# A change to a kernel

A Trainium2 kernel in raw Bass. Each change is traced through the code before it is run; then its result is given, and at the end why.

## The inputs

From the reference program:

~~~python
D_MODEL = 1024
BATCH = 1
SEQ = 256
DEPTH = 2
HEAD_DIM = 64
N_HEADS_SB = 8
N_HEADS_RET = 8
N_HEADS_SWA = 16
N_KV_SWA = 4
WINDOW = 128
Q_BLOCK = 128
RET_CHUNK = 128
ROPE_THETA = 10000.0
N_GROUPS = 4
EXPERTS_PER_GROUP = 8
N_EXPERTS = N_GROUPS * EXPERTS_PER_GROUP
TOP_K_IN_GROUP = 2
D_EXPERT = 512
MOE_BLOCK = 256
EPS = 1e-6
W_SB = N_HEADS_SB * HEAD_DIM
W_RET = N_HEADS_RET * HEAD_DIM
IN_AB = 3 * W_SB + 4 * W_RET
OUT_AB = W_SB + W_RET
W_Q_SWA = N_HEADS_SWA * HEAD_DIM
W_KV_SWA = N_KV_SWA * HEAD_DIM
IN_C = W_Q_SWA + 2 * W_KV_SWA
N_EVEN = (DEPTH + 1) // 2
N_ODD = DEPTH // 2
kernel_name = 'hybrid_sb_retnet_swa_hmoe'
_drawn_inputs = setup_inputs
def setup_inputs(seed: int = 0) -> dict:
    key = jax.random.key(seed)
    ks = jax.random.split(key, 20)
    f32 = jnp.float32
    nrm = lambda k, shape, fan_in: jax.random.normal(k, shape, f32) * (fan_in ** -0.5)
    return {
        'x': jax.random.normal(ks[0], (BATCH, SEQ, D_MODEL), f32),
        'attn_norm_g': 1.0 + 0.02 * jax.random.normal(ks[1], (DEPTH, D_MODEL), f32),
        'ffn_norm_g': 1.0 + 0.02 * jax.random.normal(ks[2], (DEPTH, D_MODEL), f32),
        'w_in_ab': nrm(ks[3], (N_EVEN, D_MODEL, IN_AB), D_MODEL),
        'w_out_ab': nrm(ks[4], (N_EVEN, OUT_AB, D_MODEL), OUT_AB),
        'ret_gn_g': 1.0 + 0.02 * jax.random.normal(ks[5], (N_EVEN, W_RET), f32),
        'w_in_c': nrm(ks[6], (N_ODD, D_MODEL, IN_C), D_MODEL),
        'b_in_c': 0.02 * jax.random.normal(ks[7], (N_ODD, IN_C), f32),
        'sinks': 0.5 * jax.random.normal(ks[8], (N_ODD, N_HEADS_SWA), f32),
        'w_out_c': nrm(ks[9], (N_ODD, W_Q_SWA, D_MODEL), W_Q_SWA),
        'b_out_c': 0.02 * jax.random.normal(ks[10], (N_ODD, D_MODEL), f32),
        'w_group': nrm(ks[11], (DEPTH, D_MODEL, N_GROUPS), D_MODEL),
        'w_expert_router': nrm(ks[12], (DEPTH, D_MODEL, N_EXPERTS), D_MODEL),
        'w_gate': nrm(ks[13], (DEPTH, N_EXPERTS, D_MODEL, D_EXPERT), D_MODEL),
        'w_up': nrm(ks[14], (DEPTH, N_EXPERTS, D_MODEL, D_EXPERT), D_MODEL),
        'w_down': nrm(ks[15], (DEPTH, N_EXPERTS, D_EXPERT, D_MODEL), D_EXPERT),
        'final_norm_g': 1.0 + 0.02 * jax.random.normal(ks[16], (D_MODEL,), f32),
    }
def setup_inputs(seed=0):
    import zlib
    import numpy as np
    out = dict(_drawn_inputs(seed))
    spreads = {}
    factors = {'sinks': 4.896, 'final_norm_g': 2.864}
    for name, (base, spread) in spreads.items():
        noise = np.random.default_rng([zlib.crc32(name.encode()), seed]).standard_normal(out[name].shape)
        drawn = base * np.exp(spread * noise) if base else spread * noise
        out[name] = __import__('jax').numpy.asarray(drawn.astype(out[name].dtype))
    for name, factor in factors.items():
        out[name] = (out[name] * factor).astype(out[name].dtype)
    return out
~~~

## The kernel

This version passes the check below. Parts that the changes do not touch are left out, as marked.

~~~python
from contextlib import ExitStack
import numpy as np
import concourse.bass as bass
from concourse import mybir
F32 = mybir.dt.float32
I32 = mybir.dt.int32
ALU = mybir.AluOpType
ACT = mybir.ActivationFunctionType
AX_X = mybir.AxisListType.X
P = 128
D = 1024
S = 256
NB = S // P
KD = D // P
HD = 64
HALF = 512
DEPTH = 2
SB_HEADS = 8
SB_GROUPS = SB_HEADS // 2
RET_HEADS = 8
TRI = 384
AB_IN = 7
AB_UNITS = AB_IN + 2
SWA_HEADS = 16
KV_HEADS = 4
C_IN = 3
C_UNITS = C_IN + 2
C_COLS = [2 * HALF, 0, HALF]
C_CHUNKS = [0, 2, 4, 6, 1, 3, 5, 7]
C_LOW, C_HIGH = AB_UNITS + 1, AB_UNITS + 2
EXPERTS = 32
GROUPS = 4
PER_GROUP = EXPERTS // GROUPS
DE = 512
MH = DE // P
CAP = 32
QUAD = P // CAP
PASSES = S // CAP
QUADS = EXPERTS // QUAD
QUAD_UNITS = 3 * QUAD
ROUTER = GROUPS + EXPERTS
RING = 7
LOOP = 8
PARKED = 3
UNIT = 4096
SPARE = 4
HALF_UNIT = UNIT // 2
EARLY_LOADS = 1
EARLY_UPS = ({6: (0, 1)}, {4: (0, 2), 6: (1, 3)})
SECOND_QUAD = (1, 4)
PER_QUAD = 5
LOGIT_PITCH = 64
# ... lines 53 to 63 left out
def by_chunk(rows):
    return rows.reshape(-1, P, KD).transpose(1, 0, 2).reshape(P, -1)
def chunk_columns(w):
    return np.ascontiguousarray(w.reshape(D, P, KD).transpose(0, 2, 1).reshape(D, D))
def out_units_by_halves(w):
# ... lines 69 to 74 stand in the diff
    return np.ascontiguousarray(w.reshape(DEPTH, QUADS, QUAD, P, KD, DE).transpose(0, 1, 3, 4, 2, 5))
def column_units(w, cols):
    return np.ascontiguousarray(np.stack([w[:, c:c + HALF].reshape(P, KD, HALF) for c in cols]))
def rotary_columns(w):
    cols = np.arange(AB_IN * HALF)
    order = [[j + i for i in (0, 2, 1, 3)] for j in range(0, RET_HEADS, 4)]
    for u in (3, 4):
        unit = [u * HALF + h * HD + half * (HD // 2) + np.arange(HD // 2) for four in order for half in range(2) for h in four]
# ... lines 83 to 92 left out
    before = (p < c).astype(f32)
# ... lines 94 to 106 left out
    one, other = np.arange(PER_GROUP)[:, None], np.arange(PER_GROUP)[None, :]
    ahead_of = np.where(other < one, -LEAST, np.where(other > one, 0, BIG))
    row = np.concatenate([np.arange(1, CAP + 1), np.arange(FAR, FAR + CAP), ahead_of.reshape(-1)])
# ... lines 110 to 114 left out
def hybrid_trunk(nc, b_in_c, sinks, w_gate, w_up, w_down, xT, w_ab, w_c, wo_ab, wo_c, gain_table, early_table,
                 late_table, decay_table, rope_table, out):
    ctx = ExitStack()
    with ctx:
# ... lines 119 to 123 left out
        hT = sb("hT", [P, KD, S])
# ... lines 125 to 130 left out
        ones = sb("ones", [P, P])
# ... lines 132 to 146 left out
        def flat(v):
            return v.rearrange("p a b -> p (a b)")
# ... lines 149 to 210 left out
        pos[0] = UNIT
        pick, pick_w = carve(NB, P), carve(NB, P)
        e_h, e_hT = carve(DE), carve(MH, P)
        pick_wT = carve(S)
# ... lines 215 to 221 stand in the diff
        outT = squared
        spent = [0]
# ... lines 224 to 235 left out
        g_ahead = small(NB * GROUPS, GROUPS)
# ... lines 237 to 240 left out
        more = small(PASSES - 1)
# ... lines 242 to 248 left out
        ident, before, neg_from = spot["ident"], spot["before"], spot["neg_from"]
# ... lines 250 to 255 left out
        bank = [ctx.enter_context(nc.psum_tensor(f"bank{i}", [P, HALF], F32)) for i in range(8)]
# ... lines 257 to 266 left out
        squares = sem("squares")
        summed = sem("summed")
        dve_chunks = sem("dve_chunks")
# ... lines 270 to 293 left out
        moe = []
        for l in range(DEPTH):
# ... lines 296 to 298 left out
            m["landed"] = [sem(f"m{l}_landed{i}") for i in range(LOOP)]
            moe.append(m)
        out_v = out.rearrange("(p k) n -> p k n", k=KD)
        FIRST_CHUNKS = [slice(0, 2), slice(2, 4), slice(4, KD)]
        wo_c_v = wo_c.rearrange("(u c p) n -> u p c n", u=2, p=P)
        H_BANKS = [0, 1, 2, 3]
# ... lines 305 to 312 stand in the diff
            return t.rearrange("p (c n) -> p c n", c=4)
        def home(s):
            return ring[:, s, :] if s < RING else arena[:, spare(s - RING):spare(s - RING) + UNIT]
        def homes(s, n):
            return store[:, s * UNIT:(s + n) * UNIT]
        def slot_in(s):
# ... lines 319 to 324 stand in the diff
            if l == 0:
                return lambda c, k: slot_halves(s)[:, k // 4, c, k % 4 * P:(k % 4 + 1) * P]
            return lambda c, k: slot_out(s)[:, c, k * P:(k + 1) * P]
        LOOP_SLOTS = [[3, 4, 5, 6, RING + 3, 0, 1, 2]] * DEPTH
        PARK_SLOTS = [RING, RING + 1, RING + 2]
# ... lines 330 to 332 left out
        def ring_place(i, j):
            if i == 0:
                v, turns = (j if j < LOOP else j - PARKED), 0
            else:
                which, t = i
                v, turns = FIRST_RING + which * QUAD_UNITS + j, 3 * t
            return v % LOOP, v // LOOP + 1 + turns
        def singly(i):
            return i == 0 or isinstance(i[1], int) and i == (0, 0)
        def landing(i, j):
            if singly(i):
                return ring_place(i, j)
            if i[0] == 0 and j >= QUAD_UNITS - 2:
                return ring_place((0, 0), j)[0], i[1] + 3
            if i[0] == 0 and j in (QUAD + 2, QUAD + 3):
                return ring_place((0, 0), QUAD + 2)[0], i[1] + 2
            return ring_place(i, j - j % QUAD)
# ... lines 350 to 370 left out
        def chunk_of(banks, k):
            return bank[banks[k % 4]][:, (k // 4) * S:(k // 4 + 1) * S]
        SQUARES = [0, KD, 2 * KD, 2 * KD + KD // 2, 3 * KD + KD // 2]
        SCALED = SQUARES
# ... lines 375 to 381 stand in the diff
            return bank[(7, 4)[b] if high else 4 + b]
        SEVENS = (2, 5, 6, C_LOW, C_HIGH)
        SEVEN_BANKS = {2: (0, 1, 3), 5: (2, 3, 1), 6: (0, 1, 2), C_LOW: (2, 3, 4), C_HIGH: (0, 1, 2)}
        PRODUCTS, TURNS, KEPT = 6, 3, 3
        LO, HI = slice(0, S), slice(S, HALF)
        def x_quarter(l, b, high):
            chunks = slice(high, KD, 2) if l else slice(4 * high, 4 * high + 4)
# ... lines 389 to 391 left out
        def w_quarter(u, high, right):
            unit = slot_in(u % RING if u < AB_UNITS else c_slot(u - AB_UNITS))
# ... lines 394 to 399 left out
        def _(sp):
# ... lines 401 to 407 left out
            def load(l, quad, j, k):
                sp.dma_start(home(LOOP_SLOTS[l][k]), units(l, quad, j)).then_inc(moe[l]["landed"][k], 16)
            def first(l, j):
                load(l, 0, j, ring_place(0, j)[0])
            def part_of_up(l, j, lo, hi, last=False):
                k = ring_place(0, j)[0]
                sp.dma_start(home(LOOP_SLOTS[l][k])[:, lo:hi], units(l, 0, j)[:, lo:hi]).then_inc(
                    moe[l]["landed"][k] if last else early_up[EARLY_UPS[l][j][0]], 16)
            def park(l, n):
                sp.dma_start(home(PARK_SLOTS[n]), units(l, 0, 2 * QUAD + n)).then_inc(parked[n], 16)
            def experts(l):
# ... lines 419 to 422 left out
                sp.dma_start(flat(hT[:]), last_rows[:, 0:HALF_UNIT]).then_inc(m["low_landed"], 16)
                sp.wait_ge(m["low_used"], 1)
                sp.dma_start(home(LOOP_SLOTS[l][0])[:, 0:HALF_UNIT], last_rows[:, HALF_UNIT:UNIT]).then_inc(m["landed"][0], 16)
                sp.wait_ge(m["low_used"], 2)
                k = ring_place((0, 0), 0)[0]
                sp.dma_start(home(LOOP_SLOTS[l][k])[:, 0:HALF_UNIT], units(l, 1, 0)[:, 0:HALF_UNIT]).then_inc(early_up[1], 16)
                sp.wait_ge(m["used"], 1)
                sp.dma_start(home(LOOP_SLOTS[l][k])[:, HALF_UNIT:UNIT], units(l, 1, 0)[:, HALF_UNIT:UNIT]).then_inc(m["landed"][k], 16)
# ... lines 431 to 437 left out
                last = sp.value_load(rounds[0:1, l, 1:2], min_val=QUADS - 1, max_val=QUADS * PASSES - 1)
                half = sp.value_load(rounds[0:1, l, 3:4], min_val=QUADS // 2 - 1, max_val=QUADS * PASSES // 2 - 1)
                def last_units(quad, k):
                    src = units_of(l, quad, QUAD_UNITS - 2, 2)
                    sp.dma_start(home(LOOP_SLOTS[l][k]), src[:, 0:UNIT]).then_inc(m["landed"][k], 16)
                    for lo, landed in ((0, m["low_landed"]), (HALF_UNIT, m["landed"][k + 1])):
                        sp.dma_start(home(LOOP_SLOTS[l][k + 1])[:, lo:lo + HALF_UNIT],
                                     src[:, UNIT + lo:UNIT + lo + HALF_UNIT]).then_inc(landed, 16)
# ... lines 446 to 494 left out
            last = experts(0)
# ... lines 496 to 543 left out
            def link(op):
                steps[0] += 1
                op.then_inc(pool_step, 1)
                pool.wait_ge(pool_step, steps[0])
# ... lines 548 to 571 left out
            def experts(l):
                m = moe[l]
                def weighted(i):
                    pool.tensor_tensor(quad_rows(pick_w), quad_rows(pick), of_quad(gate_all, i % QUADS),
                                       ALU.mult).then_inc(m["pick_w"], 1)
                pool.wait_ge(once["gates"], l + 1)
                weighted(0)
                pool.wait_ge(once["rounds"], l + 1)
                n = pool.value_load(rounds[0:1, l, 0:1], min_val=QUADS, max_val=QUADS * PASSES)
                with pool.Fori(1, n) as i:
                    pool.wait_ge(m["pick"], i + 1)
                    pool.wait_ge(m["pickT"], i)
                    weighted(i)
# ... lines 585 to 603 left out
        def _(act):
            steps = [0]
            def link(op):
                steps[0] += 1
                op.then_inc(act_step, 1)
                act.wait_ge(act_step, steps[0])
# ... lines 610 to 647 left out
            def keep(u, dst, part):
                l = u // AB_UNITS
                b, cols = ((0, LO), (0, HI), (1, HI))[part]
# ... lines 651 to 699 left out
            for j in range(2):
                act.wait_ge(ab["ret_o"], 2 * j + 2)
                act.activation(flat(r_oT[:, 2 * j:2 * j + 2, :]), bank[4 + j][:], ACT.Copy).then_inc(ab["oT"], 1)
# ... lines 703 to 709 left out
            def experts(l):
# ... lines 711 to 715 left out
                act.activation(chunk_of(H_BANKS, KD - 1), hT[:, KD - 1, :], ACT.Copy).then_inc(h_put, 1)
                tokens_out(l)
                def silu(i, first=False):
                    act.wait_ge(m["used"], PER_QUAD * i + 2)
# ... lines 720 to 725 left out
                def copy_hidden(i):
                    act.wait_ge(m["h_turned"], i + 1)
                    act.activation(flat(e_hT), bank[6][:], ACT.Copy).then_inc(m["hT"], 1)
                def copy_high(i):
                    act.wait_ge(m["used"], PER_QUAD * i)
                    act.activation(flat(e_y[:, 4:8, :]), bank[5][:], ACT.Copy).then_inc(m["y_high"], 1)
                def copy_weights(i):
                    act.wait_ge(m["pickT"], i)
                    act.activation(pick_wT, bank[7][:, 0:S], ACT.Copy).then_inc(m["pickT_sb"], 1)
                def take_first(part):
                    chunks, at = FIRST_GATHERS[part]
                    act.wait_ge(m["gathered"], part + 1)
                    act.activation(flat(xeT[:, chunks[0]:chunks[-1] + 1, :]), bank[at][:, 0:P * len(chunks)],
                                   ACT.Copy).then_inc(m["xe_high"], 1)
                def take_high(i):
                    act.wait_ge(m["gathered"], 2 * i + 6)
                    act.activation(flat(xeT[:, 4:8, :]), bank[5][:], ACT.Copy).then_inc(m["xe_high"], 1)
# ... lines 743 to 757 left out
                last = act.value_load(rounds[0:1, l, 1:2], min_val=QUADS - 1, max_val=QUADS * PASSES - 1)
# ... lines 759 to 766 left out
                copy_weights(last)
                act.wait_ge(m["pickT"], n)
                for pair in range(2):
                    op = act.activation(flat(last_wT[:, 2 * pair:2 * pair + 2, :]), bank[4 + pair][:], ACT.Copy)
# ... lines 771 to 793 stand in the diff
                    op = act.activation(flat(dst[:, 2 * j:2 * j + 2, :]), bank[banks[j]][:], ACT.Copy, scale=scale)
                op.then_inc(signal, 1)
# ... lines 796 to 807 left out
            def copy_even(pair):
# ... lines 809 to 811 left out
                act.activation(c_pT[:, 0, :], bank[C_TURN_BANK][:, 0:TRI], ACT.Copy).then_inc(cc["pT_even"], 1)
            def attended(pair):
                act.wait_ge(cc["o"], pair + 1)
                act.activation(attT[:, pair, :], bank[C_VALUE_BANK][:, 0:S], ACT.Copy).then_inc(cc["att"], 1)
# ... lines 816 to 838 left out
                    turn_in(cc["q_turned"], 2, c_qT[1], (4, 5), -(HD ** -0.5), cc["q"])
            copy_even(SWA_HEADS // 2 - 1)
# ... lines 841 to 852 stand in the diff
                act.dma_start(out_v[:, j:KD:4, :], outT[:, j:KD:4, :]).then_inc(out_done, 16)
        @block.tensor
        def _(pe):
# ... lines 856 to 877 left out
            def stay_busy(n, lhsT, rhs):
                for _ in range(n):
                    pe.matmul(bank[7][:, 0:rhs.shape[1]], lhsT, rhs, start=True, stop=True)
            def stay_warm(dst, n):
# ... lines 882 to 888 stand in the diff
                    pe.wait_ge(w_landed[s], 16 * (u // RING + 1))
                if u in (2, 3):
# ... lines 891 to 912 left out
            def product(dst, x, w, start=False, ks=range(4)):
                for k in ks:
                    op = pe.matmul(dst, x[:, k, :], w[:, k, :], start=(start and k == 0), stop=(k == 3),
                                   skip_group_check=True)
                return op
            def three_products(u):
                at, l = SEVENS.index(u), u // AB_UNITS
                sums, pair = (bank[j] for j in SEVEN_BANKS[u][0:2])
# ... lines 921 to 934 left out
                product(sums[:, LO], x_quarter(l, 0, 0), w_quarter(u, 0, 0), start=True).then_inc(sevens["product"], 1)
# ... lines 936 to 940 left out
                product(sums[:, LO], rest, w_mixed[u]).then_inc(sevens["product"], 1)
# ... lines 942 to 986 left out
            def stick_sums(g):
# ... lines 988 to 991 left out
                for s in range(2):
                    dst, t = bank[4 + 2 * (g % 2) + s], sb_w[:, 2 * (g % 2) + s, :]
                    for cols, src, m in (((0, S), (0, S), neg_from), ((P, S), (S, TRI), neg_ones[:]),
                                         ((S, TRI), (S, TRI), neg_from)):
                        op = pe.matmul(dst[:, cols[0]:cols[1]], m, t[:, src[0]:src[1]], start=False, stop=True,
                                       skip_group_check=True)
# ... lines 998 to 1051 left out
            def out_proj(l, t, unit, part, steps=range(32)):
                for step in steps:
                    k, c = divmod(step, 4)
                    op = pe.matmul(chunk_of(H_BANKS, k), unit(c, k), t[:, 4 * part + c, :],
                                   start=(part == 0 and c == 0 and k < 4), stop=(part == 1 and c == 3),
                                   skip_group_check=True)
                return op
            def logits_of(l, k):
# ... lines 1060 to 1062 left out
                for b in range(NB):
                    lo = b * LOGIT_PITCH
                    op = pe.matmul(bank[LOGIT_BANK][:, lo:lo + ROUTER], hT[:, k, b * P:(b + 1) * P],
                                   router[:, l, k, :], start=(k == 0 and b == 0), stop=(k == KD - 1),
                                   skip_group_check=True)
# ... lines 1068 to 1124 left out
            def experts(l):
# ... lines 1126 to 1128 left out
                pe.matmul(ranked_in[0], ranker[:], one[:, 0:EXPERTS], start=False, stop=True,
                          skip_group_check=True).then_inc(once["ranked"], 1)
                pe.matmul(ranked_in[1], ranker[:], one[:, EXPERTS:NB * EXPERTS], start=True, stop=False, skip_group_check=True)
# ... lines 1132 to 1138 stand in the diff
                        for k in range(4):
                            for b in range(NB):
# ... lines 1141 to 1143 left out
                def gather_first(part):
                    chunks, at = FIRST_GATHERS[part]
# ... lines 1146 to 1170 left out
                def four(place, kind, dst, lhsT, steps, cols, part=None):
                    def slot(j):
                        return LOOP_SLOTS[l][ring_place(place, j)[0]]
                    unit = {}
                    for s in range(QUAD if kind == 2 else 0):
# ... lines 1176 to 1186 stand in the diff
                        pe.wait_ge(m["low_landed"], 16 * (place[1] + EARLY_LOADS))
                    for q in range(*(part or (steps,))):
                        c = QUAD * kind + q // 2
                        if kind < 2 and q % 2 == 0 and (singly(place) or q == 0 or q == 4 and kind == 1 and place[0] == 0):
                            k, loads = landing(place, c)
                            pe.wait_ge(m["landed"][k], 16 * loads)
                            if place != 0 and singly(place) and c == 0:
                                which, loads = SECOND_QUAD
                                pe.wait_ge(early_up[which], 16 * (loads if l else 1))
                            if place == 0 and c in EARLY_UPS[l]:
                                which, loads = EARLY_UPS[l][c]
                                pe.wait_ge(early_up[which], 16 * loads)
                        for s in range(QUAD):
                            rows = slice(s * CAP, (s + 1) * CAP)
                            if kind < 2:
# ... lines 1202 to 1210 stand in the diff
                def halves(place, kind, dst, ready=()):
                    for high in range(2):
                        for signal, count in ready[high:high + 1]:
                            pe.wait_ge(signal, count)
                        four(place, kind, dst, xeT, KD, slice(0, DE), part=(4 * high, 4 * high + 4)).then_inc(m["used"], 1)
# ... lines 1216 to 1220 left out
                    op.then_inc(m["pickT"], 1)
                def combine(i):
                    pe.wait_ge(m["y_low"], i)
                    pe.wait_ge(m["y_high"], i)
                    pe.wait_ge(m["pickT_sb"], i)
                    for k in range(KD):
                        pe.matmul(chunk_of(H_BANKS, k), e_y[:, k, :], pick_wT, start=False, stop=False,
# ... lines 1228 to 1247 stand in the diff
                    for e in range(QUAD):
                        for b in range(NB):
                            for s in range(QUAD):
                                op = pe.matmul(of_block(bank[4 + e // 2], 2 * (e % 2) + b)[s * CAP:(s + 1) * CAP, :],
                                               pick_w[:, b, e * CAP:(e + 1) * CAP], ident, start=True, stop=True)
                    op.then_inc(m["pickT"], 1)
                def last_combine(e):
                    pe.wait_ge(m["y_high"], n + e)
# ... lines 1256 to 1265 stand in the diff
                    if final:
                        combine(i)
                        last_weights()
                        stay_busy(24, ident, ones[:])
                    if first:
# ... lines 1271 to 1276 left out
                        pe.transpose(bank[FULLEST_BANK][0:1, FULLEST:FULLEST + P], fullest, ident).then_inc(once["fullest_row"], 1)
                    else:
                        pe.wait_ge(m["hT"], i)
                        halves(place, 0, bank[6], ready=((m["xe"], i + 3), (m["xe_high"], i + 3)))
                        pe.wait_ge(m["pickT_sb"], i)
                    halves(place, 1, bank[7])
                    if not first:
                        pe.wait_ge(m["y_low"], i)
                        pe.wait_ge(m["y_high"], i)
# ... lines 1286 to 1297 left out
                        pe.wait_ge(h_put, KD * (l + 1))
                    if not first and not final:
# ... lines 1300 to 1310 stand in the diff
                    four(place, 2, bank[4], e_hT, MH, slice(0, HALF))
                    four(place, 2, bank[5], e_hT, MH, slice(HALF, D)).then_inc(m["used"], 1)
# ... lines 1313 to 1316 left out
                last = pe.value_load(rounds[0:1, l, 1:2], min_val=QUADS - 1, max_val=QUADS * PASSES - 1)
                half = pe.value_load(rounds[0:1, l, 3:4], min_val=QUADS // 2 - 1, max_val=QUADS * PASSES // 2 - 1)
# ... lines 1319 to 1324 left out
            for b in range(NB):
                for i, k in enumerate(C_CHUNKS):
# ... lines 1327 to 1331 left out
                    if b == 0 and i % 2:
                        pe.wait_ge(dve_chunks, i // 2 + 1)
# ... lines 1334 to 1377 left out
            def swa_values(pair):
                cols = slice(pair // 2 * HD, (pair // 2 + 1) * HD)
# ... lines 1380 to 1440 left out
            out_chunk(SWA_HEADS // 2 - 2, 7, KD).then_inc(cc["rows_used"], 1)
# ... lines 1442 to 1448 stand in the diff
                for s in range(QUAD):
                    op = pe.matmul(bank[4][s * CAP:(s + 1) * CAP, 0:HD], ones[:, 0:CAP], squared[:, k, s * HD:(s + 1) * HD],
# ... lines 1451 to 1458 left out
        def _(dve):
            steps = [0]
            def link(op):
                steps[0] += 1
                op.then_inc(dve_step, 1)
                dve.wait_ge(dve_step, steps[0])
            def sum_squares(k):
                if k == 1:
                    dve.wait_ge(squares, 2)
                    dve.tensor_tensor(sq_sum[:], squared[:, 0, :], squared[:, 1, :], ALU.add).then_inc(dve_step, 1)
                    steps[0] += 1
                if k > 1:
                    dve.wait_ge(squares, k + 1)
# ... lines 1472 to 1478 left out
            def mean_out(n, t):
                dve.wait_ge(ms_done, n + 1)
                dve.tensor_scalar(ms[:, n, :], t[:, SUMS:SUMS + NB], EPS, None, ALU.add).then_inc(ms_out, 1)
# ... lines 1482 to 1484 left out
            def sum_x(l):
                whole, rest, high, apart = x_sums[l]
                dve.wait_ge(scaled, SCALED[2] + len(ACT_CHUNKS) if l else KD)
# ... lines 1488 to 1570 left out
            def shift(v):
                dst = (r_qT, r_kT)[v]
                dve.wait_ge(ab["roped"], v + 1)
                for frm, to, chunk, cols, sign in ((0, 1, 0, slice(S, HALF), ALU.add), (2, 3, 0, slice(S, HALF), ALU.add),
                                                   (1, 0, 1, slice(0, S), ALU.subtract), (3, 2, 1, slice(0, S), ALU.subtract)):
                    rows, at = slice(frm * CAP, (frm + 1) * CAP), slice(to * CAP, (to + 1) * CAP)
# ... lines 1577 to 1628 left out
            for b in range(NB):
# ... lines 1630 to 1635 left out
                rows = heads_of[0][:, b * RET_HEADS:(b + 1) * RET_HEADS, :]
                dve.tensor_tensor(rows, rows, spread(gn_rstd[:, b], HD), ALU.mult).then_inc(ab["gn"], 1)
# ... lines 1638 to 1648 left out
            def mixer_out(l, done):
                for k in range(KD):
                    dve.wait_ge(done, k + 1)
                    residual(k, H_BANKS, bias=l == 1)
                    if k < KD - 1:
                        dve.wait_ge(h_done, KD * l + k + 1)
                        dve.tensor_copy(chunk_of(H_BANKS, k), hT[:, k, :]).then_inc(h_put, 1)
# ... lines 1656 to 1658 left out
            def experts(l):
                m = moe[l]
                dve.wait_ge(once["logits"], l + 1)
                rows = bank[LOGIT_BANK][:, 0:NB * LOGIT_PITCH].rearrange("p (b n) -> p b n", b=NB)
                def against(t, n):
                    return t.unsqueeze(2).broadcast_to([P, NB, n, n]), spread(t, n)
                def counted(t, n):
                    return t.rearrange("p (b e) j -> p b e j", b=NB)
# ... lines 1667 to 1676 stand in the diff
                                                  in1=rows[:, b, GROUPS:ROUTER].rearrange("p (g e) -> p g e", g=GROUPS),
                                                  op0=ALU.is_lt, op1=ALU.mult)
# ... lines 1679 to 1695 left out
                def take_first(part):
                    chunks, at = FIRST_GATHERS[part]
                    dve.wait_ge(m["gathered"], part + 1)
                    dve.tensor_copy(flat(xeT[:, chunks[0]:chunks[-1] + 1, :]), bank[at][:, 0:P * len(chunks)]).then_inc(m["xe"], 1)
# ... lines 1700 to 1728 left out
                def take_low(i):
                    dve.wait_ge(m["gathered"], 2 * i + 5)
                    dve.tensor_copy(flat(xeT[:, 0:4, :]), bank[4][:]).then_inc(m["xe"], 1)
                def hidden(i, scale=None):
                    dve.wait_ge(m["silu"], i + 1)
                    dve.wait_ge(m["used"], PER_QUAD * i + 4)
# ... lines 1735 to 1739 left out
                def copy_low(i):
                    dve.wait_ge(m["used"], PER_QUAD * i)
                    dve.tensor_copy(flat(e_y[:, 0:4, :]), bank[4][:]).then_inc(m["y_low"], 1)
# ... lines 1743 to 1771 left out
                last = dve.value_load(rounds[0:1, l, 1:2], min_val=QUADS - 1, max_val=QUADS * PASSES - 1)
                with dve.Fori(1, last) as i:
                    copy_low(i)
                    one_hot(i + 1)
                    hidden(i)
# ... lines 1777 to 1783 stand in the diff
            for k in DVE_CHUNKS:
                op = dve.tensor_copy(hT[:, k, :], chunk_of(H_BANKS, k))
            link(op)
            for k in DVE_CHUNKS:
                op = dve.scalar_tensor_tensor(out=squared[:, k, :], in0=hT[:, k, :], scalar=1.0 / D, in1=hT[:, k, :],
                                              op0=ALU.mult, op1=ALU.mult)
            link(op)
# ... lines 1791 to 1797 stand in the diff
                    link(op)
            op.then_inc(summed, 1)
# ... lines 1800 to 1833 left out
            def query_block(u, b):
                signal = sevens["kept_last"] if b else sevens["whole"]
                dve.wait_ge(signal, SEVENS.index(u) + 1)
                cols = C_COLS[u - AB_UNITS]
# ... lines 1838 to 1897 left out
                inverse(pair)
            copy_odd(SWA_HEADS // 2 - 1)
# ... lines 1900 to 1908 stand in the diff
                op = dve.tensor_scalar(hg[:, k, :], hT[:, k, :], gains[:, 4, k:k + 1], None, ALU.mult)
            op.then_inc(dve_step, 1)
# ... lines 1911 to 1923 left out
def kernel(**inputs):
    import concourse.bacc as bacc
    from concourse.bass_utils import run_bass_kernel_spmd
    nc = bacc.Bacc("TRN2", target_bir_lowering=False, num_devices=1, dynamic_dma_scratch_size=1024)
# ... lines 1928 to 1934 stand in the diff
    arrays["wo_ab"], arrays["wo_c"] = (chunk_columns(np.asarray(inputs[n])[0]) for n in ("w_out_ab", "w_out_c"))
    arrays["wo_ab"] = out_units_by_halves(arrays["wo_ab"])
    arrays["gain_table"], arrays["early_table"], arrays["late_table"], arrays["decay_table"] = tables(
# ... lines 1938 to 1944 left out
~~~

## The check

Each version is built for the chip and then run in the instruction-level simulator with its race detector on. The run must end, and the outputs must be finite and agree with the reference within bounds. A version can fail by a data race, a semaphore race, a deadlock, NaN or inf, wrong values, a read of memory that it has not written, or a refusal by the build. The simulator fills memory that was never written with NaN and refuses most reads of bytes that still belong to an earlier tile. The race detector takes semaphore waits and drains, with what follows from them, as order. Queue order serves between TensorE's matmuls and transposes, except in the row-tile case below; on another engine it does not order a compute instruction's write after an earlier compute instruction's read, whatever the distance. It also counts as data races, when nothing orders them, two engines on one PSUM bank and 32-partition quadrant, reads included; two matmuls from different row tiles of one tiling mode into one bank and quadrant; and two Pool instructions in which different Q7 cores both read or both write the same 16 partitions, the cores being counted from each operand's start partition. A wait on an engine's compute instruction covers its earlier compute instructions. Most reads of SBUF or PSUM bytes last written under another tensor's name are refused, padding included.

## Change 1, to the kernel above

~~~diff
--- before.py
+++ after.py
@@ -69,6 +69,8 @@
     return np.ascontiguousarray(w.reshape(2, 4, P, 2, HALF).transpose(0, 2, 3, 1, 4).reshape(2, P, UNIT))
 def down_by_chunk(w):
     return np.ascontiguousarray(w.reshape(DEPTH, EXPERTS, DE, P, KD).swapaxes(3, 4).reshape(DEPTH, EXPERTS, DE, D))
+def halves_aside(w):
+    return np.ascontiguousarray(w.reshape(DEPTH, EXPERTS, P, MH, 2, HALF).swapaxes(3, 4))
 def experts_aside(w):
     return np.ascontiguousarray(w.reshape(DEPTH, QUADS, QUAD, P, UNIT).swapaxes(2, 3))
 def chunks_aside(w):
@@ -215,7 +217,7 @@
         assert pos[0] <= DESK_END
         e_y = hg[:].rearrange("p k n -> p (k n)")[:, 0:D].rearrange("p (k c) -> p k c", k=KD)
         xeT = hg[:].rearrange("p k n -> p (k n)")[:, D:D + KD * P].rearrange("p (k n) -> p k n", k=KD)
-        early_rows = [flat(hT[:])[:, 0:D], flat(hT[:])[:, D:2 * D]]
+        early_columns = flat(hT[:])[:, 0:HALF_UNIT].rearrange("p (q c) -> p q c", q=MH)
         last_y = xeT.rearrange("p (e j) n -> p e j n", e=QUAD)
         last_wT = e_y.rearrange("p (e j) n -> p e (j n)", e=QUAD)
         squared = hr[:].rearrange("p b k c -> p (b k c)").rearrange("p (k n) -> p k n", k=KD)
@@ -305,8 +307,9 @@
         C_IN_BANKS = [[6, 7], [2, 3], [0, 1]]
         C_TURN_BANK, C_VALUE_BANK = 6, 7
         LAST_BANKS = [4, 5, 6, 7]
+        HALF_BANKS = [LAST_BANKS[3], LAST_BANKS[1]]
         LOGIT_BANK, SUM_BANK, FULLEST_BANK = 6, 7, 5
-        RANKS, FULLEST, SUMS = 2 * LOGIT_PITCH, 256, 448
+        RANKS, FULLEST, APART, SUMS = 2 * LOGIT_PITCH, 256, 384, 448
         def as_in(t):
             return t.rearrange("p (k n) -> p k n", k=KD)
         def as_out(t):
@@ -319,6 +322,8 @@
             return as_in(home(s))
         def slot_out(s):
             return as_out(home(s))
+        def down_columns(s):
+            return home(s).rearrange("p (h q c) -> p q h c", h=2, q=MH)
         def slot_halves(s):
             return home(s).rearrange("p (h c n) -> p h c n", h=2, c=4)
         def out_rows(l, s):
@@ -375,7 +380,7 @@
         ACT_CHUNKS, DVE_CHUNKS = (0, 4, 1, 5), (2, 6, 3, 7)
         assert C_CHUNKS == [k for both in zip(ACT_CHUNKS, DVE_CHUNKS) for k in both]
         C_PIECES = [slice(0, 2), slice(2, 4), slice(4, KD)]
-        ACT_LAST, DVE_LAST = (0, 4, 1, 5, 2, 6), (3, 7)
+        ACT_SQUARES, ACT_LAST, DVE_LAST = (0, 1, 4, 5), (0, 1, 2, 4, 5, 6), (3, 7)
         FIRST_GATHERS = [((0,), 4), ((1,), 5), ((2,), 7), ((3,), 4), ((4, 5), 5), ((6, 7), 7)]
         ranked_in = [bank[LOGIT_BANK][:, RANKS:RANKS + EXPERTS], bank[7][:, 0:EXPERTS]]
         def hr_bank(b, high):
@@ -771,23 +776,33 @@
                 op.then_inc(m["pickT_sb"], 1)
                 silu(last)
                 copy_hidden(last)
-                for e in range(QUAD):
+                for e in range(QUAD - 1):
                     act.wait_ge(m["used"], PER_QUAD * (last + 1) + e)
                     act.activation(flat(last_y[:, e]), bank[LAST_BANKS[e]][:, 0:S], ACT.Copy).then_inc(m["y_high"], 1)
                     if l == DEPTH - 1 and e == 0:
                         act.activation(sink_neg[:, 0:1], ones[:, 0:1], ACT.Sqrt)
-                act.wait_ge(m["combined"], 1)
-            experts(0)
+                for j in range(2):
+                    act.wait_ge(m["used"], PER_QUAD * (last + 1) + QUAD - 1 + j)
+                    act.activation(last_y[:, QUAD - 1, j, :], bank[HALF_BANKS[j]][:, j * P:(j + 1) * P],
+                                   ACT.Copy).then_inc(m["y_high"], 1)
+                    if j == 0:
+                        act.wait_ge(m["combined"], 1)
+                        for k in (ACT_SQUARES, ACT_LAST)[l]:
+                            if k < QUAD:
+                                square_out(k)
+                act.wait_ge(m["combined"], 2)
             def scale_out(n, k):
                 act.activation(hg[:, k, :], chunk_of(H_BANKS, k), ACT.Copy, scale=gains[:, n, k:k + 1]).then_inc(scaled, 1)
             def square_out(k):
                 act.activation(squared[:, k, :], chunk_of(H_BANKS, k), ACT.Square, scale=D ** -0.5).then_inc(squares, 1)
+            experts(0)
             for k in ACT_CHUNKS:
                 scale_out(2, k)
             for k in ACT_CHUNKS:
                 act.activation(hT[:, k, :], chunk_of(H_BANKS, k), ACT.Copy)
-            for k in ACT_CHUNKS:
-                square_out(k)
+            for k in ACT_SQUARES:
+                if k >= QUAD:
+                    square_out(k)
             def turn_in(done, n, dst, banks, scale, signal):
                 act.wait_ge(done, n)
                 for j in range(2):
@@ -841,12 +856,13 @@
             attended(SWA_HEADS // 2 - 1)
             experts(1)
             for k in ACT_LAST:
-                square_out(k)
+                if k >= QUAD:
+                    square_out(k)
             scale_out(4, ACT_LAST[0])
             act.wait_ge(ones_set, 3)
             act.wait_ge(ms_done, NORMS)
             act.activation(sq_sum[:, 0:HD], bank[4][:, 0:HD], ACT.Sqrt, bias=eps[:, 0:1]).then_inc(ms_out, 1)
-            for k in ACT_LAST[1:]:
+            for k in (4, 1, 5, 2, 6):
                 scale_out(4, k)
             for j in range(1, KD // 2, 2):
                 act.wait_ge(out_ready, j + 1)
@@ -882,7 +898,7 @@
                 for _ in range(n):
                     pe.matmul(dst, ident, ones[:], start=False, stop=True, skip_group_check=True)
             pe.wait_ge(ones_set, 1)
-            stay_busy(6, ones[:], ones[:])
+            stay_busy(10, ones[:], ones[:])
             def in_proj(u):
                 s = u % RING
                 if u > 0:
@@ -1132,7 +1148,6 @@
                 pe.matmul(ranked_in[1], ones[:], one[:, 0:EXPERTS], start=False, stop=True,
                           skip_group_check=True).then_inc(once["ranked"], 1)
                 pe.wait_ge(hr_done, 8 * l + 4)
-                stay_warm(bank[4][:, 0:P], 2)
                 def gather(i):
                     pe.wait_ge(m["pick"], i + 1)
                     for high in range(2):
@@ -1176,11 +1191,11 @@
                         j = QUAD * kind + s
                         if place == 0 and j - 2 * QUAD < PARKED:
                             pe.wait_ge(parked[j - 2 * QUAD], 16 * (l + 1))
-                            unit[s] = slot_out(PARK_SLOTS[j - 2 * QUAD])
+                            unit[s] = down_columns(PARK_SLOTS[j - 2 * QUAD])
                         else:
                             k, loads = landing(place, j)
                             pe.wait_ge(m["landed"][k], 16 * loads)
-                            unit[s] = slot_out(slot(j))
+                            unit[s] = down_columns(slot(j))
                     if place == 0 and kind == 2:
                         pe.wait_ge(m["low_landed"], 16 * EARLY_LOADS)
                     if place != 0 and place[0] == 0 and kind == 2:
@@ -1202,9 +1217,9 @@
                                 at = (q % 2) * HALF_UNIT + s * DE
                                 moving = home(slot(c))[:, at:at + DE]
                             elif place == 0 and s == QUAD - 1:
-                                moving = (*early_rows, unit[s][:, 0, :], unit[s][:, 1, :])[q][:, cols]
+                                moving = (early_columns[:, q, :], unit[s][:, q, 0, :])[cols.start // HALF]
                             else:
-                                moving = unit[s][:, q, cols]
+                                moving = unit[s][:, q, cols.start // HALF, :]
                             op = pe.matmul(dst[rows, :], lhsT[:, q, rows], moving,
                                            start=(q == 0), stop=(q == steps - 1))
                     return op
@@ -1228,20 +1243,28 @@
                                   skip_group_check=True)
                 def last_down(e, t):
                     k, loads = landing((0, t), 2 * QUAD + e)
-                    unit = slot_out(LOOP_SLOTS[l][ring_place((0, 0), 2 * QUAD + e)[0]])
-                    if e == QUAD - 1:
+                    unit = down_columns(LOOP_SLOTS[l][ring_place((0, 0), 2 * QUAD + e)[0]])
+                    pe.wait_ge(m["landed"][k], 16 * loads)
+                    if e == 0:
+                        pe.wait_ge(m["pickT_sb"], n)
+                    for q in range(MH):
+                        for s in range(QUAD):
+                            op = pe.matmul(bank[LAST_BANKS[e]][s * CAP:(s + 1) * CAP, 0:S], e_hT[:, q, e * CAP:(e + 1) * CAP],
+                                           unit[:, q, :, s * P:(s + 1) * P], start=(q == 0), stop=(q == MH - 1))
+                    op.then_inc(m["used"], 1)
+                def last_down_half(j, t):
+                    e = QUAD - 1
+                    k, loads = landing((0, t), 2 * QUAD + e)
+                    unit = down_columns(LOOP_SLOTS[l][ring_place((0, 0), 2 * QUAD + e)[0]])
+                    if j == 0:
                         pe.wait_ge(m["low_landed"], 16 * (t + EARLY_LOADS))
                     else:
                         pe.wait_ge(m["landed"][k], 16 * loads)
-                    if e == 0:
-                        pe.wait_ge(m["pickT_sb"], n)
                     for q in range(MH):
-                        if e == QUAD - 1 and q == MH // 2:
-                            pe.wait_ge(m["landed"][k], 16 * loads)
-                        by_strip = unit[:, q, :].rearrange("p (j s n) -> p s j n", j=2, s=QUAD)
                         for s in range(QUAD):
-                            op = pe.matmul(bank[LAST_BANKS[e]][s * CAP:(s + 1) * CAP, 0:S], e_hT[:, q, e * CAP:(e + 1) * CAP],
-                                           by_strip[:, s], start=(q == 0), stop=(q == MH - 1))
+                            op = pe.matmul(bank[HALF_BANKS[j]][s * CAP:(s + 1) * CAP, j * P:(j + 1) * P],
+                                           e_hT[:, q, e * CAP:(e + 1) * CAP], unit[:, q, j, s * P:(s + 1) * P],
+                                           start=(q == 0), stop=(q == MH - 1))
                     op.then_inc(m["used"], 1)
                 def last_weights():
                     pe.wait_ge(m["pick_w"], n)
@@ -1256,10 +1279,20 @@
                     for j in range(2):
                         for s in range(QUAD):
                             rows = slice(s * CAP, (s + 1) * CAP)
-                            op = pe.matmul(chunk_of(H_BANKS, s + 4 * j), last_y[rows, e, j, :], last_wT[rows, e, :],
-                                           start=False, stop=e == QUAD - 1, skip_group_check=True)
-                    if e == QUAD - 1:
-                        op.then_inc(m["combined"], 1)
+                            pe.matmul(chunk_of(H_BANKS, s + 4 * j), last_y[rows, e, j, :], last_wT[rows, e, :],
+                                      start=False, stop=False, skip_group_check=True)
+                def last_combine_half(j):
+                    pe.wait_ge(m["y_high"], n + QUAD - 1 + j)
+                    if j == 1 and l == 0:
+                        pe.wait_ge(squares, SQUARES[2] + 2)
+                    if j == 1 and l == 1:
+                        pe.wait_ge(squares, SQUARES[4] + 3)
+                        pe.wait_ge(dve_chunks, KD // 2 + 1)
+                    for s in range(QUAD):
+                        rows = slice(s * CAP, (s + 1) * CAP)
+                        op = pe.matmul(chunk_of(H_BANKS, s + 4 * j), last_y[rows, QUAD - 1, j, :],
+                                       last_wT[rows, QUAD - 1, :], start=False, stop=True, skip_group_check=True)
+                    op.then_inc(m["combined"], 1)
                 def quad(i, place, first=False, second=False, final=False):
                     if not first:
                         turn_weights(i)
@@ -1300,11 +1333,15 @@
                         combine(i)
                     pe.wait_ge(m["hT"], i + 1)
                     if final:
-                        for e in range(QUAD):
+                        for e in range(QUAD - 1):
                             last_down(e, half)
                             if e:
                                 last_combine(e - 1)
-                        last_combine(QUAD - 1)
+                        last_down_half(0, half)
+                        last_combine(QUAD - 2)
+                        last_combine_half(0)
+                        last_down_half(1, half)
+                        last_combine_half(1)
                         return
                     pe.wait_ge(m["xe"], i + 4)
                     pe.wait_ge(m["xe_high"], i + 4)
@@ -1442,7 +1479,7 @@
             pe.wait_ge(cc["att"], SWA_HEADS // 2)
             out_proj_high(1, attT, out_rows(1, c_slot(4)), cc["out"], range(3, 4))
             experts(1)
-            sums = ((0, squares, 1), (4, squares, 2), (1, squares, 3), (3, dve_chunks, 5), (5, squares, 4), (2, squares, 5),
+            sums = ((0, squares, 1), (1, squares, 2), (2, squares, 3), (3, dve_chunks, 5), (4, squares, 4), (5, squares, 5),
                     (7, dve_chunks, 6), (6, squares, 6))
             for i, (k, done, count) in enumerate(sums):
                 pe.wait_ge(done, count + (SQUARES[4] if k in ACT_LAST else 0))
@@ -1667,10 +1704,12 @@
                 def of_rank(rank, n):
                     return rank.unsqueeze(2).broadcast_to([P, NB, GROUPS, n])
                 link(dve.tensor_copy(g_log, rows[:, :, 0:GROUPS]))
-                link(dve.tensor_tensor(counted(g_ahead, GROUPS), rows[:, :, 0:GROUPS].unsqueeze(2).broadcast_to([P, NB, GROUPS, GROUPS]),
+                g_apart = bank[LOGIT_BANK][:, APART:APART + NB * GROUPS * GROUPS].rearrange(
+                    "p (b e j) -> p b e j", b=NB, e=GROUPS)
+                link(dve.tensor_tensor(g_apart, rows[:, :, 0:GROUPS].unsqueeze(2).broadcast_to([P, NB, GROUPS, GROUPS]),
                                        spread(g_log, GROUPS), ALU.subtract))
                 g_table = ahead_of[:, 0:GROUPS, 0:GROUPS].unsqueeze(1).broadcast_to([P, NB, GROUPS, GROUPS])
-                link(dve.tensor_tensor(counted(g_ahead, GROUPS), counted(g_ahead, GROUPS), g_table, ALU.is_gt))
+                link(dve.tensor_tensor(counted(g_ahead, GROUPS), g_apart, g_table, ALU.is_gt))
                 link(dve.tensor_reduce(flat(g_rank), g_ahead, AX_X, ALU.add))
                 for b in range(NB):
                     op = dve.scalar_tensor_tensor(out=e_own[:, b], in0=spread(g_rank[:, b], PER_GROUP), scalar=0.5,
@@ -1777,7 +1816,7 @@
                     take_low(i + 1)
                 copy_low(last)
                 hidden(last)
-                dve.wait_ge(m["combined"], 1)
+                dve.wait_ge(m["combined"], 2 - l)
             experts(0)
             for k in DVE_CHUNKS:
                 dve.tensor_scalar(hg[:, k, :], chunk_of(H_BANKS, k), gains[:, 2, k:k + 1], None, ALU.mult).then_inc(dve_chunks, 1)
@@ -1791,7 +1830,7 @@
             link(dve.tensor_tensor(sq_sum[:], squared[:, 2, :], squared[:, 6, :], ALU.add))
             link(dve.tensor_tensor(sq_sum[:], sq_sum[:], squared[:, 3, :], ALU.add))
             link(dve.tensor_tensor(sq_sum[:], sq_sum[:], squared[:, 7, :], ALU.add))
-            for i, k in enumerate(ACT_CHUNKS):
+            for i, k in enumerate(ACT_SQUARES):
                 dve.wait_ge(squares, SQUARES[2] + i + 1)
                 op = dve.tensor_tensor(sq_sum[:], sq_sum[:], squared[:, k, :], ALU.add)
                 if i < KD // 2 - 1:
@@ -1900,9 +1939,9 @@
             mixer_out(1, cc["out"])
             experts(1)
             for k in DVE_LAST:
-                op = dve.tensor_copy(hT[:, k, :], chunk_of(H_BANKS, k))
-            link(op)
-            for k in DVE_LAST:
+                if k >= QUAD:
+                    dve.wait_ge(moe[1]["combined"], 2)
+                link(dve.tensor_copy(hT[:, k, :], chunk_of(H_BANKS, k)))
                 dve.scalar_tensor_tensor(out=squared[:, k, :], in0=hT[:, k, :], scalar=1.0 / D, in1=hT[:, k, :],
                                          op0=ALU.mult, op1=ALU.mult).then_inc(dve_chunks, 1)
             for k in DVE_LAST:
@@ -1928,7 +1967,7 @@
     arrays = {f"in_{name}": np.ascontiguousarray(inputs[name]) for name in _INS}
     for name in ("w_gate", "w_up"):
         arrays["in_" + name] = chunks_aside(np.asarray(inputs[name])).reshape(DEPTH, QUADS, P, QUAD * UNIT)
-    arrays["in_w_down"] = experts_aside(down_by_chunk(np.asarray(inputs["w_down"]))).reshape(DEPTH, QUADS, P, QUAD * UNIT)
+    arrays["in_w_down"] = experts_aside(halves_aside(down_by_chunk(np.asarray(inputs["w_down"])))).reshape(DEPTH, QUADS, P, QUAD * UNIT)
     arrays["xT"] = np.ascontiguousarray(np.asarray(inputs["x"])[0].T.reshape(P, KD, S))
     arrays["w_ab"] = column_units(rotary_columns(np.asarray(inputs["w_in_ab"])[0]), range(0, AB_IN * HALF, HALF))
     arrays["w_c"] = np.ascontiguousarray(column_units(np.asarray(inputs["w_in_c"])[0], C_COLS)[:, :, C_CHUNKS])
~~~

### Trace

1. The hunks in order.
 - `halves_aside` reorders w_down on the host.
 - `early_rows` becomes `early_columns`, a view of hT.
 - `HALF_BANKS` = [7, 5] and `APART` = 384 are new, and so is the view `down_columns`.
 - `ACT_SQUARES` is (0,1,4,5) and `ACT_LAST` is (0,1,2,4,5,6).
 - The Activation tail copies the last expert in two halves and squares low chunks after `combined` 1.
 - Two later square loops keep only k >= 4, and the scale order becomes an explicit tuple.
 - The warm-up goes from 6 to 10, and one `stay_warm` on bank 4 is gone.
 - `four`, `last_down`, the new `last_down_half`, `last_combine` and the new `last_combine_half` use the new layout.
 - `sums` is reordered and `g_apart` goes to bank 6.
 - Vector waits on `combined` change, and so does its DVE_LAST loop.

2. Does the host layout agree with the views? `down_by_chunk` gives rows DE, row p*4+q, and columns k*128+n. `halves_aside` reshapes to (P, 4, 2, 512) and swaps to (P, 2, 4, 512). `experts_aside` flattens that to 4096 per partition. `down_columns` reads `"p (h q c) -> p q h c"` with h=2, q=4, c=512. The order matches, with h=0 holding chunks 0-3 and h=1 chunks 4-7.

3. The first quad, expert s=3, is special. SP loads `last_rows[:, 0:HALF_UNIT]` into hT, all 2048 elements, which is now h=0. The rest goes to the first half of loop slot 0. The code takes `early_columns[:, q, :]` for cols.start=0 and `unit[s][:, q, 0, :]` for cols.start=512. The latter is flat q*512, inside the loaded 2048. `ring_place(0, 11)` is v=8, giving slot 0, load 2, so the landed wait covers it, and low_landed covers hT.

4. Other experts use `unit[s][:, q, cols.start // HALF, :]`, a [128, 512] operand at h*2048+q*512. In `last_down`, `unit[:, q, :, s * P:(s + 1) * P]` has free dims 2 by 128. It holds chunks s and s+4, for a 256-column output, the same pair as the old `by_strip`.

5. Is each half waited for? `last_units` sends the low half of the second unit with `low_landed` and the upper half with `landed[k + 1]`. `last_down_half(0)` waits on low_landed and reads only h=0. The call with j=1 waits on `landed`, whose load count is half+3 as in the old code, and reads h=1. Closed.

6. Semaphore counts on `used`: four from the two `halves` calls, then e=0 makes 5*(last+1). So e=1, 2 give +1, +2 and the halves +3, +4. Activation waits `PER_QUAD * (last + 1) + QUAD - 1 + j`, that is +3 and +4. On y_high, the last `copy_high` leaves n-1, since combine(i) waits for i with i=last. Copies e=0,1,2 reach n, n+1, n+2, and the halves n+3, n+4. `last_combine_half` waits `n + QUAD - 1 + j`, the same numbers.

7. Deadlock between Activation and TensorE? TensorE issues half 0, combine 2, combine half 0 (combined 1), half 1, then waits for y_high n+4 and the squares. Activation copies half 0, waits combined 1, squares, then waits used +4 and copies half 1. TensorE increments used +4 before any wait on the squares, so neither side waits on the other in a circle. Layer 1 also waits on dve_chunks 5, which Vector reaches after `dve.wait_ge(m["combined"], 2 - l)`, a wait for 1.

8. PSUM sharing in the H banks is the sharp place. `chunk_of(H_BANKS, k)` puts chunks 0-3 in columns 0:256 of banks 0-3 and chunks 4-7 in columns 256:512. Half 1 therefore writes the banks that Activation reads for its early squares; the Trainium skill's PSUM page makes that a collision at any address within a bank and quadrant.
 - Layer 0: Activation reads chunks 0 and 1, and TensorE waits `SQUARES[2] + 2` = 18, starting from 16. Vector waits combined 2.
 - Layer 1: Activation reads 0, 1, 2 and TensorE waits 28+3 = 31. Vector reads chunk 3 of bank 3, and `KD // 2 + 1` = 5 follows the four dve_chunks of layer 0. The copy is linked before the square that increments.

 Vector's chunk 7 then waits `moe[1]["combined"], 2`. All readers are ordered.

9. Bank 5 is reused by half 1, columns 128:256, after expert 1 used it. Activation's read of expert 1 is y_high n+1, and `last_combine(1)` waits for that before half 1 is issued. Starting the group clears only bits of finished sums. Bank 7 takes half 0, where the old fourth expert went. In `last_combine_half`, row tile s writes only bank s, so different row tiles do not meet in a bank.

10. Does the early `squared` write hit live data? It is hr, the gather source; every gather precedes combined 1 on TensorE, and Activation waits on it. Vector's early hT[:, 3, :] write follows the last TensorE read of `early_columns` through the same wait. hg, holding last_y and last_wT, is written only after combined 2: Activation at its final wait, Vector after the k=7 wait.

11. Square counts. In layer 0 the order 0,1 then 4,5 makes four, and Vector's loop over ACT_SQUARES adds in that order. Layer 1 produces 0,1,2 then 4,5,6. `sums` waits 1,2,3 for 0,1,2; 4,5,6 for 4,5,6; and 5 and 6 on dve_chunks for 3 and 7. All agree. The scale order 0, then (4,1,5,2,6), is the old order, so unseen consumers of `scaled` count the same chunks. In the tails Activation uses banks 0-2 while Vector uses bank 3; in layer 0 the split is 0,1 against 2,3.

12. `square_out` and `scale_out` are now defined before `experts(0)` is called, so the closure finds them.

13. Is `g_apart` legal and safe? It takes columns 384:416 of bank 6; rows are 0:128, ranks 128:160. The first op has one PSUM input and an fp32 PSUM output; the second has one PSUM input and an SBUF table. Each is linked, so the write precedes the read. The access lies between `g_log`'s read and the `e_own` read of the same bank, so the bank is already Vector's over that span. `g_ahead` is fully written before the reduce.

14. The warm-up adds four matmuls on bank 7 before any product. The removed `stay_warm` only accumulated onto bank 4 ahead of gathers; the gather flags are partly unseen, but it could not have supplied useful data. SP's unseen waits on `used` or `combined` after the loop cannot be checked here; the unit that now finishes later lives in slot RING+3, in the arena.

15. Weighing: layout, counts, collisions and circular waits all close on printed lines. The riskiest new access is the half-1 combine into banks 0-3 while Activation and Vector read their low halves. It is closed by `pe.wait_ge(squares, SQUARES[4] + 3)` and its companions. The remaining risk is an unseen SP wait that counted the old fourth `used` or first `combined` as the end. The forecast is a pass.

Verdict before the run: it passes the check (chance of passing: 85 in 100).

### Result

The version passed the check.

## Why change 1 passed

A near version failed with a data race:

~~~text
PsumBankConflict: PSUM bank conflict (core 0): PE WRITE(bank0) and the earlier PE WRITE(bank0) both use PSUM bank 0, partitions 0-31, and nothing orders them: the earlier instruction is PE instruction #1563 and engine PE is only synchronized with PE instructions through #1554. PSUM collision: two Tensor Engine matmuls from different row tiles (stationary operands at SBUF partitions 0 and 64, tiling mode 32x128) write the same PSUM bank quadrant (partitions 0-127 and 0-127) without ordering. The PE array runs different row tiles of one tiling mode concurrently; on trn2 this is NRT error 1004 (PSUM_COLLISION) at 4 or more fp32 columns per matmul and silently wrong sums at 1-2 columns.
[cut]
~~~

From that version to this one (the hunks that bear on the fault; 12 others are left out):

~~~diff
--- before.py
+++ after.py
@@ -28,5 +28,4 @@
 C_COLS = [2 * HALF, 0, HALF]
 C_CHUNKS = [0, 2, 4, 6, 1, 3, 5, 7]
-DOWN_CHUNKS = ((0, 1, 4, 5), (2, 3, 6, 7))
 C_LOW, C_HIGH = AB_UNITS + 1, AB_UNITS + 2
 EXPERTS = 32
@@ -1291,7 +1284,12 @@
                 def last_combine_half(j):
                     pe.wait_ge(m["y_high"], n + QUAD - 1 + j)
+                    if j == 1 and l == 0:
+                        pe.wait_ge(squares, SQUARES[2] + 2)
+                    if j == 1 and l == 1:
+                        pe.wait_ge(squares, SQUARES[4] + 3)
+                        pe.wait_ge(dve_chunks, KD // 2 + 1)
                     for s in range(QUAD):
                         rows = slice(s * CAP, (s + 1) * CAP)
-                        op = pe.matmul(chunk_of(H_BANKS, DOWN_CHUNKS[j][s]), last_y[rows, QUAD - 1, j, :],
+                        op = pe.matmul(chunk_of(H_BANKS, s + 4 * j), last_y[rows, QUAD - 1, j, :],
                                        last_wT[rows, QUAD - 1, :], start=False, stop=True, skip_group_check=True)
                     op.then_inc(m["combined"], 1)
~~~

The easiest break is the combine of the fourth expert. Its four strips, `last_y[rows, QUAD - 1, j, :]`, start at partitions 0, 32, 64 and 96, so they are four row tiles, and the PSUM skill page says different row tiles must not write one bank at the same time. The line that keeps this right is `chunk_of(H_BANKS, s + 4 * j)`: `chunk_of` takes `banks[k % 4]`, so strip s reaches bank s for both halves, as in `last_combine`.

The near version wrote `chunk_of(H_BANKS, DOWN_CHUNKS[j][s])`. For j=0, `(0, 1, 4, 5)` sends strips 0 and 2 to chunks 0 and 4, both in bank 0. That matches the message: bank 0, stationary partitions 0 and 64, tiling mode 32x128. Likely #1554 ends `last_down_half(0)`, the eight matmuls of `last_combine(QUAD - 2)` follow, and #1563 is strip 0 of the half.

The price of the new mapping is that half 1 writes banks whose low halves Activation and Vector have just read. The added waits, `SQUARES[2] + 2` = 18, `SQUARES[4] + 3` = 31 and `KD // 2 + 1` = 5, order that. No run of this mapping without those waits is shown.

On a chip. No chip run of this version is shown, and a pass in the simulator leaves that open.

The trace in hindsight. The forecast was right. Step 9 decided it: "row tile s writes only bank s" is the property that the near version broke. Step 15 ranked the half-1 combine against the readers of step 8 as riskier; those waits recount to 18, 31 and 5 and hold. Step 14 left SP's unseen waits and the gather flags open, and step 6 took n as last+1 from left-out lines; the pass settles these for the simulator only.

To carry over. When a change remaps output chunks for matmuls of one tiling mode whose stationary operands start at different 32-partition strips, compute the bank of each strip and check that no two strips land in one bank and quadrant without a wait on the earlier one or an explicit drain between them. If the remap moves writes into banks that other engines read early, count a wait for each such reader.
